# A change to a kernel

A Trainium2 kernel in raw Bass. Each change is traced through the code before it is run; then its result is given, and at the end why.

## The inputs

From the reference program:

~~~python
D_MODEL = 1024
BATCH = 1
SEQ = 1024
DEPTH = 1
GRID_W = 64
CTX_LEN = 256
MLA_HEADS = 8
QK_NOPE = 128
QK_ROPE = 64
V_DIM = 128
Q_LORA = 384
KV_LORA = 256
ROPE_BASE = 10000.0
ROPE_PAIRS = QK_ROPE // 4
Q_BLOCK = 128
ATTN_SCALE = (QK_NOPE + QK_ROPE) ** -0.5
MLA_WIDTH = MLA_HEADS * V_DIM
ML_HEADS = 4
ML_INNER = 1024
ML_HEAD_DIM = ML_INNER // ML_HEADS
QKV_BLOCK = 4
QKV_NBLK = ML_INNER // QKV_BLOCK
CONV_W = 5
CHUNK = 128
N_EXPERTS = 16
EXPERT_FF = 1024
CAP_FACTOR = 2
EPS = 1e-6
IN_SIZES = (Q_LORA, KV_LORA, QK_ROPE, ML_INNER, ML_INNER, D_MODEL, D_MODEL)
IN_DIM = Q_LORA + KV_LORA + QK_ROPE + 2 * ML_INNER + 2 * D_MODEL
DEPTH_2 = 2
D_MIX = D_MODEL
W_F = D_MIX // 4
W_ATT = D_MIX // 4
W_CONV = D_MIX // 4
W_POOL = D_MIX // 4
HEAD_DIM = 64
N_HEADS = W_ATT // HEAD_DIM
N_KV_HEADS = N_HEADS // 2
GQA = N_HEADS // N_KV_HEADS
KV_DIM = N_KV_HEADS * HEAD_DIM
ATT_SCALE = HEAD_DIM ** -0.5
ROPE_FREQS = HEAD_DIM // 4
ROPE_THETA = 10000.0
F_HEADS = 4
def setup_inputs(seed=0):
    out = dict(first_inputs(seed))
    for name, value in second_inputs(seed + 1).items():
        if name != "x":
            out[name + "_2"] = value
    return out
def setup_inputs(seed=0):
    import zlib
    import numpy as np
    out = dict(_drawn_inputs(seed))
    spreads = {}
    factors = {'ctx': 5.923,
     'c_ctx': 4.805,
     'b_mod': 3.984,
     'norm1': 8.0,
     'q_norm': 8.0,
     'w_uq': 4.228,
     'kv_norm': 8.0,
     'conv_b': 8.0,
     'ml_norm': 8.0,
     'ml_skip': 8.0,
     'norm2': 8.0,
     'final_norm': 2.93,
     'ctx_2': 8.0,
     'c_ctx_2': 6.458,
     'b_mod_2': 2.769,
     'q_gain_2': 23.506,
     'k_gain_2': 23.594,
     'conv_b_2': 42.648,
     'pool_scale_2': 10.571}
    for name, (base, spread) in spreads.items():
        noise = np.random.default_rng([zlib.crc32(name.encode()), seed]).standard_normal(out[name].shape)
        drawn = base * np.exp(spread * noise) if base else spread * noise
        out[name] = __import__('jax').numpy.asarray(drawn.astype(out[name].dtype))
    for name, factor in factors.items():
        out[name] = (out[name] * factor).astype(out[name].dtype)
    return out
~~~

## The kernel

This version passes the check below. Parts that the changes do not touch are left out, as marked.

~~~python
from contextlib import ExitStack
import numpy as np
import concourse.bass as bass
from concourse import mybir
F32 = mybir.dt.float32
FR = mybir.dt.float32r
I32 = mybir.dt.int32
U32 = mybir.dt.uint32
ALU = mybir.AluOpType
ACT = mybir.ActivationFunctionType
AX = mybir.AxisListType
ds = bass.ds
P = 128
BANK = 512
D = 1024
KD = D // P
N_LAT, N_CTX = 1024, 256
N_ALL = N_CTX + N_LAT
LT, CT = N_LAT // P, N_CTX // P
NT = LT + CT
EPS = 1e-6
# ... lines 22 to 31 left out
N_EXP, FF = 16, 1024
CAP = 2 * N_LAT // N_EXP
FT = FF // P
PA_NORM1, PA_QN, PA_KVN, PA_CB, PA_MLN, PA_SKIP, PA_CW, PA_BM = 0, 8, 11, 13, 21, 29, 37, 77
PB_C, PB_NORM, PB_PS, PB_CB, PB_CW, PB_QG, PB_KG = 0, 32, 48, 52, 56, 68, 70
D_IN2 = 2816
H2, KVH, HD = 4, 2, 64
ATT2_SCALE = HD ** -0.5
T_Q, T_K, T_V, T_ZA, T_UF, T_ZF, T_B, T_C, T_H, T_ZC, T_UP, T_ZP = 0, 2, 3, 4, 6, 8, 10, 12, 14, 16, 18, 20
def tables():
# ... lines 42 to 55 left out
    inv = (10000.0 ** (-np.arange(16, dtype=f) / f(16))).astype(f)
# ... lines 57 to 61 left out
    for n, name in ((N_LAT, "lat"), (N_CTX, "ctx")):
# ... lines 63 to 65 left out
        norm = 1.0 / np.sqrt(n * 64.0)
# ... lines 67 to 72 left out
        for i, w in enumerate((2, 4, 8, 16)):
            left, right = w // 2, w - 1 - w // 2
# ... lines 75 to 85 left out
class Phase(ExitStack):
# ... lines 87 to 89 left out
    def sb(self, name, shape, dt=F32, side=None):
        return self.enter_context(self.nc.sbuf_tensor(f"{self.tag}_{name}", shape, dt, side=side))
    def ps(self, name, shape, dt=F32):
        return self.enter_context(self.nc.psum_tensor(f"{self.tag}_{name}", shape, dt))
    def sem(self, name):
        self.sems.append(self.nc.alloc_semaphore(f"{self.tag}_{name}"))
        return self.sems[-1]
# ... lines 97 to 103 left out
        self.eng, self.sem, self.n, self.base = eng, sem, 0, 0
# ... lines 105 to 108 left out
def accumulate(nc, out, pairs):
    last = len(pairs) - 1
    for n, (lhsT, rhs) in enumerate(pairs):
        mm = nc.tensor.matmul(out, lhsT, rhs, start=n == 0, stop=n == last)
    return mm
def rows(ap):
    return ap.rearrange("(r p) -> r p", p=P)
def spread(ap, parts=P):
# ... lines 117 to 145 stand in the diff
                pool.memset(raw[:], 0.0).then_inc(zero, 1)
                pool.memset(g.ones[:], 1.0)
                pool.memset(g.pick[:], 0.0).then_inc(zero, 1)
                pool.wait_ge(zero, 2)
                pool.memset(g.pick[:, 32:33], 1.0).then_inc(picked, 1)
# ... lines 151 to 178 stand in the diff
                sp.dma_start(g.bg[:], spread(io["b_gate"])).then_inc(rest_in, 16)
                sp.wait_ge(scaled, 1)
                sp.dma_start(g.bd_dram.rearrange("t p q n -> p q t n"), bd[:]).then_inc(stored, 16)
                sp.wait_ge(stored, 16)
# ... lines 183 to 200 stand in the diff
                        pe.wait_ge(copied, n - 1)
                    for k in range(4):
# ... lines 203 to 208 stand in the diff
                    accumulate(nc, pw[:, t * 16:t * 16 + 16], [(bdt[:, q, t, :], wg[:, q * KD + t, :]) for q in (0, 1)])
# ... lines 210 to 228 stand in the diff
                        ins = dve.tensor_tensor(
                            bd[:, q, t, :].rearrange("p (n k) -> p n k", k=4),
# ... lines 231 to 248 stand in the diff
        x = ph.sb("x", [P, NT, D])[:] if scratch is None else \
            scratch[:, 0:NT * D].rearrange("p (t n) -> p t n", n=D)
        y = None if low is None else scratch[:, NT * D:(NT + 2) * D].rearrange("p (j k n) -> p j k n", j=2, k=KD)
# ... lines 252 to 258 stand in the diff
                 "high_done", "low_done")
        gain_done, squared, var_done, root_done, inv_done, xn_done, turned, out_a, out_b, high_done, low_done = (
            ph.sem(n) for n in names)
        def target(n, k):
            col = tiles[n][1]
            return hT[:, k, col:col + P] if low is None else y[:, n % 2, k, :]
# ... lines 265 to 271 stand in the diff
                    prefetch(sp)
            @block.scalar
            def _(act):
                def squares(m):
                    act.wait_ge(x_in[m], 16)
                    for n in (2 * m, 2 * m + 1):
                        ins = act.activation(junk[:, n % 2], x[:, n, :], ACT.Square, accum_out=total[:, n:n + 1])
# ... lines 279 to 295 stand in the diff
                        ins.then_inc(out_a, 1)
                        if low is not None:
                            act.wait_ge(out_a, n + 1)
                            act.wait_ge(out_b, n + 1)
                            col = tiles[n][1]
                            act.activation(hT[:, :, col:col + P], y[:, n % 2], ACT.Copy).then_inc(high_done, 1)
# ... lines 302 to 309 left out
            def _(dve):
                def scale_rows(m):
                    dve.wait_ge(squared, m + 1)
                    pair = slice(2 * m, 2 * m + 2)
                    dve.tensor_scalar(var[:, pair], total[:, pair], 1.0 / D, EPS, ALU.mult, ALU.add).then_inc(var_done, 1)
                    dve.wait_ge(root_done, m + 1)
                    dve.reciprocal(inv[:, pair], root[:, pair]).then_inc(inv_done, 1)
                    dve.wait_ge(inv_done, m + 1)
                    for n in (2 * m, 2 * m + 1):
                        dve.tensor_scalar(x[:, n, :], x[:, n, :], inv[:, n:n + 1], None, ALU.mult).then_inc(xn_done, 1)
                for s in range(2):
# ... lines 321 to 344 stand in the diff
                    for k in range(KD):
                        mm = pe.transpose(tp[:, n % SLOTS, k // 4, (k % 4) * P:(k % 4 + 1) * P],
                                          x[:, n, k * P:(k + 1) * P], g.ident[:])
                    mm.then_inc(turned, 1)
HALF_RING, HIGH_RING, QUARTERS = 4, 3, 3
PAD = TAPS // 2
W_PAD = N_ALL + 3 * PAD
OFF_CTX, OFF_LAT = PAD, 2 * PAD + N_CTX
def padded(c):
    return OFF_CTX + c * P if c < CT else OFF_LAT + (c - CT) * P
# ... lines 355 to 373 stand in the diff
    slot = m % HALF_RING
    if name == "kr":
        for side in range(2):
            sp.dma_start(g.raw[:, slot, :, side * ROPE:(side + 1) * ROPE], view[:, :, COL_KR:COL_KR + ROPE]
                         ).then_inc(g.raw_in[slot], 8 * 2)
    else:
        col = FIRST_COL[name] + t * P
        sp.dma_start(g.raw[:, slot], view[:, :, col:col + P]).then_inc(g.raw_in[slot], 16)
# ... lines 382 to 384 left out
def mod_source(io, n):
    src, at, _ = MOD_BLOCKS[n]
# ... lines 387 to 391 left out
def project_first(nc, g):
    io = g.io
    KH = KD // 2
    n_out = W_PAD - 2 * PAD
    with Phase(nc, "in") as ph:
        raw, raw_in = g.raw, g.raw_in
        wh, wl = ph.sb("wh", [P, HIGH_RING, KH, P], FR), ph.sb("wl", [P, HIGH_RING, KH, P], FR)
        ssq = ph.sb("ssq", [P, N_LAT])
        ssk = ph.sb("ssk", [P, N_ALL])
        sqt = ph.sb("sqt", [P, W_PAD])
        kr = ph.sb("kr", [P, N_ALL])
        xm = ph.sb("xm", [P, W_PAD])
        cv, xc = sqt, ssk
# ... lines 405 to 411 stand in the diff
        ps = ph.ps("ps", [P, 2, 3, BANK])
        ex = ph.ps("ex", [P, BANK])
        gacc = ph.ps("gacc", [P, BANK])
        freed = [ph.sem(f"freed{j}") for j in range(2)]
        w_got = [ph.sem(f"w_got{j}") for j in range(QUARTERS)]
        names = ("high", "low", "used", "ex_full", "ex_dve", "ex_act", "cs_in", "zeroed", "sq_taken", "sums_ready",
# ... lines 418 to 420 left out
        (high, low, used, ex_full, ex_dve, ex_act, cs_in, zeroed, sq_taken, sums_ready, root_ready, lat_done,
         kpe_ready, kpe_high, tap, conv_done, xc_done, gated, x_out, s1_done, s1_out, so_out, so_ready, bias_in, bias_used,
         quarter, mod_ready, row_out, row_ready, dve_step, gates_full, grow_ready, gt_full, mul_step) = (
            ph.sem(n) for n in names)
        chunks_of = lambda name: ALL_CHUNKS if name in ("kv", "kr", "xm") else LAT_CHUNKS
        n_tiles = len(FIRST)
# ... lines 427 to 433 stand in the diff
        def lat_of(i):
            return ps[:, i % 2, 0:2, :].rearrange("p c n -> p (c n)")
        def multiplied(eng, i):
            eng.wait_ge(used, 2 * i + 2)
        def evicted(eng, tile):
            eng.wait_ge(freed[AT[tile] % 2], AT[tile] // 2 + 1)
        with nc.Block() as block:
            @block.sync
            def _(sp):
# ... lines 443 to 455 left out
                at = 0
                for u in range(QUARTERS):
                    quarter_in(u)
                for i, (name, t) in enumerate(FIRST):
                    for m in (2 * i + HALF_RING, 2 * i + HALF_RING + 1):
# ... lines 461 to 467 stand in the diff
            def _(pool):
                pool.memset(bias[:], 0.0).then_inc(zeroed, 1)
                for a in (0, OFF_CTX + N_CTX, OFF_LAT + N_LAT):
                    pool.memset(xm[:, a:a + PAD], 0.0).then_inc(zeroed, 1)
# ... lines 472 to 486 left out
                for i, (name, t) in enumerate(FIRST):
# ... lines 488 to 496 left out
                    if name == "xm":
                        pool.wait_ge(xc_done, t + 1)
                        pool.dma_start(g.xm_dram[t], xm[:]).then_inc(x_out, 16)
                        pool.dma_start(g.xc_dram[t], xc[:]).then_inc(x_out, 16)
                for sem, n in ((s1_out, 16 * KD), (so_out, 16 * KD), (x_out, 32 * KD), (row_out, 32 * len(MOD_BLOCKS))):
                    pool.wait_ge(sem, n)
            @block.tensor
            def _(pe):
                def multiply(i):
# ... lines 506 to 508 left out
                    for h in range(2):
                        slot = (2 * i + h) % HIGH_RING
                        pe.wait_ge(low, 2 * i + h + 1)
# ... lines 512 to 521 left out
                def sum_squares(n):
# ... lines 523 to 526 left out
                    accumulate(nc, ex[:, 0:cn], [(g.ones[:], src)]).then_inc(ex_full, 1)
                def rotate(n):
                    c0, cn = LAT_CHUNKS[n]
                    pe.wait_ge(ex_dve, len(sums) + n)
                    accumulate(nc, ex[:, 0:cn], [(g.rot[:], kr[:, c0:c0 + cn])]).then_inc(ex_full, 1)
                def mod_rows(n):
                    pe.wait_ge(mod_ready, n + 1)
                    if n:
# ... lines 535 to 541 stand in the diff
                    for c, (c0, cn) in enumerate(ALL_CHUNKS):
                        a = padded(c0 // P)
                        out = gacc[32 * c:32 * c + 16, 0:cn]
# ... lines 545 to 575 left out
            def _(act):
                def high_part(m):
                    if m < 2 * n_tiles:
# ... lines 579 to 581 left out
                        act.activation(wh[:, m % HIGH_RING], raw[:, m % HALF_RING], ACT.Copy).then_inc(high, 1)
                def squares(i, m, dst):
                    if m:
                        act.wait_ge(sq_taken, m)
                    for cols, src in pieces(i):
                        act.activation(dst[:, cols.start - dst_at(m):cols.stop - dst_at(m)], src, ACT.Copy)
                    for cols, src in pieces(i):
                        ins = act.activation(sqt[:, cols], src, ACT.Square)
                    ins.then_inc(freed[i % 2], 1)
# ... lines 591 to 632 left out
                def roots():
                    act.wait_ge(sums_ready, 2)
                    act.activation(ssq[:], ssq[:], ACT.Sqrt).then_inc(root_ready, 1)
                    act.activation(ssk[:], ssk[:], ACT.Sqrt).then_inc(root_ready, 1)
# ... lines 637 to 639 left out
                def row(n):
                    act.wait_ge(ex_full, RMS_USES + n + 1)
                    if n:
                        act.wait_ge(row_out, 32 * n)
                    act.activation(mrow[:], ex[0:64, :], ACT.Copy).then_inc(ex_act, 1)
                    act.wait_ge(ex_act, n + 1)
                    col = mod_source(io, n)[2]
                    for s in range(2):
                        act.dma_start(g.modrow[s:s + 1, col:col + BANK], mrow[32 * s:32 * s + 1, :]).then_inc(row_out, 16)
                for m in range(HIGH_RING):
                    high_part(m)
                for i, (name, t) in enumerate(FIRST):
                    high_part(2 * i + HIGH_RING)
                    evict(i)
                    high_part(2 * i + HIGH_RING + 1)
                    if i >= 1 and FIRST[i - 1][0] == "xm":
# ... lines 656 to 662 stand in the diff
                            row(n)
                for n in range(len(MOD_BLOCKS)):
                    if block_at[n] >= n_tiles:
                        row(n)
                act.wait_ge(gated, KD)
                act.wait_ge(bias_used, len(MOD_BLOCKS))
# ... lines 669 to 671 left out
            def _(dve):
                step = Steps(dve, dve_step)
                mstep = Steps(dve, mul_step)
                def low_part(m):
                    if m < 2 * n_tiles:
                        dve.wait_ge(high, m + 1)
                        dve.tensor_tensor(wl[:, m % HIGH_RING], raw[:, m % HALF_RING], wh[:, m % HIGH_RING].bitcast(F32),
                                          ALU.subtract).then_inc(low, 1)
                def mod_quarter(u):
                    n, q = divmod(u, 4)
                    blk, conds = min(MOD_BLOCKS[n][0], 1), MOD_BLOCKS[n][2]
# ... lines 683 to 693 stand in the diff
                                                           bias[:] if q == 0 and k == 0 else a, ALU.mult, ALU.add)
                            mstep.n += 1
# ... lines 696 to 702 left out
                def variances(a, b):
                    for n in range(a, b):
                        q, (c0, cn) = sums[n]
                        dve.wait_ge(ex_full, n + 1)
# ... lines 707 to 723 left out
                def key_rope():
                    dve.wait_ge(cs_in, 32)
                    t1 = sqt[:, 0:N_LAT]
                    for n, (c0, cn) in enumerate(LAT_CHUNKS):
                        a = c0 - N_CTX
                        dve.wait_ge(ex_full, len(sums) + n + 1)
# ... lines 730 to 737 left out
                def conv(t):
# ... lines 739 to 741 left out
                    for tp in range(TAPS):
# ... lines 743 to 746 left out
                        else:
                            dve.wait_ge(tap, t * (TAPS - 1) + tp)
                            dve.scalar_tensor_tensor(cv[:, 0:n_out], src, cw, cv[:, 0:n_out], ALU.mult,
                                                     ALU.add).then_inc(tap if tp < TAPS - 1 else conv_done, 1)
                for m in range(HIGH_RING):
                    low_part(m)
                done = 0
                for i, (name, t) in enumerate(FIRST):
                    low_part(2 * i + HIGH_RING)
                    low_part(2 * i + HIGH_RING + 1)
                    if i == AT["kr", 0]:
                        variances(0, 2)
                    if i == AT["z", 0]:
                        variances(2, 5)
                    if i == AT["gml", 0]:
# ... lines 762 to 769 stand in the diff
                    for u in range(done, quarters_by(i)):
                        mod_quarter(u)
                    done = quarters_by(i)
# ... lines 773 to 780 left out
def attention(nc, g):
    io = g.io
    with Phase(nc, "att") as ph:
# ... lines 784 to 835 left out
        with nc.Block() as block:
# ... lines 837 to 855 left out
            def _(pool):
                def gate(head, j, first):
# ... lines 858 to 950 left out
            def _(act):
# ... lines 952 to 954 left out
                def exp(head, t):
                    act.wait_ge(bias_ready, head * LT + t + 1)
                    act.activation(p[:, t % 2, :], sc[:, t % 2].rearrange("p b n -> p (b n)")[:, 0:N_ALL], ACT.Exp,
                                   bias=st[:, t % 2, 1:2], scale=ATT_SCALE,
                                   accum_out=st[:, t % 2, 2:3]).then_inc(exped, 1)
# ... lines 960 to 1006 left out
            def _(dve):
# ... lines 1008 to 1022 left out
                def low(head, n, order, lo, hi):
# ... lines 1024 to 1060 left out
def gate_rows(nc, g):
    io = g.io
    with Phase(nc, "gro") as ph:
# ... lines 1064 to 1073 left out
        tp = ph.ps("tp", [P, 2, BANK])
        loaded, cleared, rev_done, cat_done = ph.sem("loaded"), ph.sem("cleared"), ph.sem("rev_done"), ph.sem("cat_done")
        turned, copied, dve_step, act_step = ph.sem("turned"), ph.sem("copied"), ph.sem("dve_step"), ph.sem("act_step")
# ... lines 1077 to 1180 left out
def mlstm(nc, g):
    io = g.io
    with Phase(nc, "mls") as ph:
        xc = ph.sb("xc", [P, 2, 2, N_ALL])
        xm = ph.sb("xm", [P, 2, 2, W_PAD])
# ... lines 1186 to 1204 left out
        S, H, U = sb_, hb, ub
# ... lines 1206 to 1234 left out
        with nc.Block() as block:
# ... lines 1236 to 1353 left out
            def _(dve):
# ... lines 1355 to 1357 left out
                with dve.Fori(0, ML_HEADS // 2) as i:
# ... lines 1359 to 1361 left out
                    for j in range(2):
# ... lines 1363 to 1369 left out
                        for u in range(NT):
# ... lines 1371 to 1393 left out
                            if u >= CT:
# ... lines 1395 to 1405 left out
                                for d in range(2):
                                    c = tile_of(u, d) - CT
                                    dst = g.hs[:, c, ds(head * DH, DH)]
                                    first = u - CT < LT // 2
# ... lines 1410 to 1417 left out
    io = g.io
# ... lines 1419 to 1424 left out
def readout(nc, g):
    io = g.io
    with Phase(nc, "rdo") as ph:
# ... lines 1428 to 1431 left out
        tp = ph.ps("tp", [P, 2, 2, BANK])
        names = ("squared", "var_done", "root_done", "inv_done", "scaled", "turned", "out", "skipped", "gated", "merged")
        squared, var_done, root_done, inv_done, scaled, turned, out, skipped, gated, merged = (ph.sem(n) for n in names)
# ... lines 1435 to 1493 left out
    io = g.io
# ... lines 1495 to 1499 left out
        junk = ph.sb("junk", [P, D])
        st = ph.sb("st", [P, 2, 8])
        pr = ph.sb("pr", [P, 2, N_EXP])
        acc = ph.ps("acc", [P, 2, 2, BANK])
        tp = ph.ps("tp", [P, 2, BANK])
        lg = ph.ps("lg", [P, BANK])
        at = ph.ps("at", [P, BANK])
        x_in = [ph.sem(f"x_in{j}") for j in range(2)]
        stored = [ph.sem(f"stored{j}") for j in range(2)]
        multiplied, x1_done, squared, var_done, root_done = (ph.sem(n) for n in (
            "multiplied", "x1_done", "squared", "var_done", "root_done"))
        h2_done, turned, h2t_done, logits, nmax, exped, aff, aff_t, aff_c, dve_step = (ph.sem(n) for n in (
            "h2_done", "turned", "h2t_done", "logits", "nmax", "exped", "aff", "aff_t", "aff_c", "dve_step"))
# ... lines 1513 to 1617 left out
UNITS = 12 * N_EXP
# ... lines 1619 to 1626 left out
    src = g.io[name][e].rearrange("(u k p) n -> u p k n", p=P, k=2)
# ... lines 1628 to 1634 left out
        zero = ph.sb("zero", [P, D])
        tp = ph.ps("tp", [P, BANK])
        dve_step, found, turned, cleared, stored = (ph.sem(n) for n in (
            "dve_step", "found", "turned", "cleared", "stored"))
# ... lines 1639 to 1671 left out
        raw, raw_in = g.raw, g.raw_in
# ... lines 1673 to 1679 left out
        gate_ps, up_ps, tp, dn = (ph.ps(n, [P, 2, BANK]) for n in ("gate", "up", "tp", "dn"))
# ... lines 1681 to 1891 left out
    io = g.io
# ... lines 1893 to 1896 left out
        junk = ph.sb("junk", [P, 2, D])
        st = ph.sb("st", [P, LT, 4])
        loaded = ph.sem("loaded")
        x_in = [ph.sem(f"x_in{n}") for n in range(LT)]
        names = ("x2_done", "squared", "var_done", "root_done", "out_done", "dve_step", "stored")
        x2_done, squared, var_done, root_done, out_done, dve_step, stored = (ph.sem(n) for n in names)
# ... lines 1903 to 1943 left out
ORDER = (T_Q, T_Q + 1, T_K, T_V, T_C, T_H, T_C + 1, T_H + 1, T_B, T_B + 1, T_ZC, T_ZC + 1, T_UP, T_UP + 1, T_ZP, T_ZP + 1,
         T_UF, T_UF + 1, T_ZA, T_ZA + 1, T_ZF, T_ZF + 1)
Q_AT, K_AT, V_AT, UF_AT, ZF_AT, ZA_AT, N_PARTS = 0, 2, 3, 4, 6, 8, 10
# ... lines 1947 to 1952 left out
def project_in(nc, g, l, last, streams):
    io = g.io
# ... lines 1955 to 1960 left out
    with Phase(nc, f"pr{l}") as ph:
        raw, raw_in = g.raw, g.raw_in
# ... lines 1963 to 1968 left out
        ps = ph.ps("ps", [P, 2, 3, BANK])
        ex = ph.ps("ex", [P, 2, BANK])
# ... lines 1971 to 1983 left out
        turned = {T_Q: 4, T_Q + 1: 6, T_K: 8}
# ... lines 1985 to 1993 left out
        with nc.Block() as block:
# ... lines 1995 to 2150 left out
            def _(dve):
# ... lines 2152 to 2210 left out
                def rope(tile):
                    at = K_AT if tile == T_K else Q_AT + tile - T_Q
# ... lines 2213 to 2286 left out
def attention_2(nc, g, l, last, prefetch):
    with Phase(nc, f"at{l}") as ph:
        raw = ph.sb("raw", [P, N_ALL])
# ... lines 2290 to 2295 left out
        total, inv = ph.sb("total", [P, 4]), ph.sb("inv", [P, 4])
# ... lines 2297 to 2303 left out
        scored, maxed, bias_ready, exped, inv_ready, raw_in, high, low, y_done, cleared, y_turned = (
# ... lines 2305 to 2321 left out
        with nc.Block() as block:
# ... lines 2323 to 2392 left out
            def _(act):
                def exp(n):
                    h, q0, keys = items[n]
                    act.wait_ge(bias_ready, n + 1)
                    act.activation(p[:, n % 2, 0:keys], sc[:, n % 2].rearrange("p b n -> p (b n)")[:, 0:keys], ACT.Exp,
                                   bias=st[:, n % 2, 1:2], scale=g.rq[:, q0 // P, h:h + 1],
                                   accum_out=total[:, n % 4:n % 4 + 1]).then_inc(exped, 1)
# ... lines 2400 to 2473 left out
def fourier(nc, g, l, streams):
    with Phase(nc, f"f{l}") as ph:
        turned = ph.sb("turned", [P, 2, 2, BANK])
# ... lines 2477 to 2625 left out
def project_out(nc, g, l, jobs):
    io = g.io
    with Phase(nc, f"po{l}") as ph:
        w = g.wo
        gate = ph.sb("gate", [P, 2, D])
        x = ph.sb("x", [P, 2, D])
        y = ph.sb("y", [P, 2, D])
        acc = ph.ps("acc", [P, 2, 2, BANK])
        loaded = ph.sem("loaded")
        x_in = [ph.sem(f"x_in{j}") for j in range(2)]
        stored = [ph.sem(f"stored{j}") for j in range(2)]
# ... lines 2637 to 2639 left out
        with nc.Block() as block:
# ... lines 2641 to 2667 left out
            def _(dve):
                dve.wait_ge(loaded, 32)
                for n, (_, _, s, _) in enumerate(tiles):
                    j = n % 2
                    dve.wait_ge(multiplied, n + 1)
                    if n >= 2:
                        dve.wait_ge(stored[j], 16 * (n // 2))
                    dve.tensor_tensor(y[:, j, :], acc[:, j].rearrange("p c n -> p (c n)"), gate[:, s, :],
                                      ALU.mult).then_inc(y_done, 1)
                    dve.wait_ge(x_in[j], 16 * (n // 2 + 1))
# ... lines 2678 to 2680 left out
    io = g.io
    for i, (name, _, n) in enumerate(reversed(streams)):
# ... lines 2683 to 2701 left out
                g.raw = pw.sb("raw", [P, HALF_RING, KD // 2, P])
# ... lines 2703 to 2727 left out
def program(nc, io, out):
    g = Shared()
    g.io, g.out = io, out
    with ExitStack() as whole:
        def sb(name, shape, stack=whole, dt=F32, tag="g", side=None):
            return stack.enter_context(nc.sbuf_tensor(f"{tag}_{name}", shape, dt, side=side))
        def dram(name, shape, dt=F32):
            return nc.dram_tensor("g_" + name, shape, dt).ap()
        g.ident, g.rev, g.ones, g.block64, g.rot = (sb(n, [P, P]) for n in ("ident", "rev", "ones", "block64", "rot"))
        g.causal = sb("causal", [P, 2, P])
        g.pa = sb("pa", [P, P])
        g.pb = sb("pb", [P, P])
        g.mod1 = sb("mod1", [P, 2, 16])
        g.c2 = sb("c2", [P, 2, KD, 2])
        g.pick = sb("pick", [P, 32 + P])
# ... lines 2743 to 2751 left out
        g.x1 = dram("x1", [N_LAT, D])
        g.h2 = dram("h2", [N_LAT, D])
        g.moe = dram("moe", [N_LAT, D])
# ... lines 2755 to 2760 stand in the diff
                g.gts = sb("gts", [P, NT, 16], first)
                with ExitStack() as att:
                    g.ql = sb("ql", [P, QL, N_LAT], att)
# ... lines 2764 to 2766 left out
                    with Phase(nc, "iw") as iw:
                        g.hT, g.hT_low = (iw.sb(n, [P, KD, N_ALL], FR) for n in ("h_high", "h_low"))
                        g.raw = iw.sb("raw", [P, HALF_RING, KD // 2, P])
                        g.raw_in = [iw.sem(f"raw_in{m}") for m in range(HALF_RING)]
# ... lines 2771 to 2781 stand in the diff
                    g.gidx = sb("gidx", [P, N_EXP], moe, U32, side="right")
                    g.yT = sb("yT", [P, HEADS, N_LAT], first, side="right")
                    attention(nc, g)
                g.cols = sb("cols", [P, ML_HEADS, NT, 6, 2], first)
# ... lines 2786 to 2796 left out
                g.raw = wts.sb("raw", [P, RING, 2, D])
# ... lines 2798 to 2815 left out
    arrays, io = {}, {}
    def give(name, a):
        arrays[f"in_{name}"] = a
        io[name] = nc.dram_tensor(f"in_{name}", a.shape, mybir.dt.from_np(a.dtype), kind="ExternalInput").ap()
# ... lines 2820 to 2828 left out
~~~

## The check

Each version is built for the chip and then run in the instruction-level simulator with its race detector on. The run must end, and the outputs must be finite and agree with the reference within bounds. A version can fail by a data race, a semaphore race, a deadlock, NaN or inf, wrong values, a read of memory that it has not written, or a refusal by the build. The simulator fills memory that was never written with NaN and refuses most reads of bytes that still belong to an earlier tile.

## Change 1, to the kernel above

~~~diff
--- before.py
+++ after.py
@@ -117,29 +117,39 @@
     return bass.AP(tensor=ap.tensor, offset=ap.offset, ap=[[0, parts]] + [list(x) for x in ap.ap])
 def modulation(nc, g):
     io = g.io
+    NB = 4
     with Phase(nc, "mod") as ph:
+        craw = ph.sb("craw", [32, P])
         raw = ph.sb("raw", [P, 2, P])
-        w = [ph.sb(f"w{j}", [P, KD, BANK]) for j in range(4)]
+        w = [ph.sb(f"w{j}", [P, KD, BANK]) for j in range(NB)]
         c4 = ph.sb("c4", [P, 4, KD])
         dense = ph.sb("dense", [P, 3, KD, 4])
         block4 = ph.sb("block4", [P, P])
         wg = ph.sb("wg", [P, 3 * KD, 16])
         bd = ph.sb("bd", [P, 3, KD, P])
         bdt = ph.sb("bdt", [P, 3, KD, P])
+        mrow = ph.sb("mrow", [2, NB * BANK])
+        junk = ph.sb("junk", [P, 2, D])
+        total, var, root, inv = (ph.sb(n, [P, NT]) for n in ("total", "var", "root", "inv"))
+        x = g.scratch[:, 0:NT * D].rearrange("p (t n) -> p t n", n=D)
         tp = ph.ps("tp", [P, 2, BANK])
         acc = ph.ps("acc", [P, BANK])
+        row = ph.ps("row", [P, 2, BANK])
         ps = ph.ps("ps", [P, 2, BANK])
         pw = ph.ps("pw", [P, BANK])
-        names = ("ident_in", "par_in", "par_t", "par_c", "zero", "act_c", "dve_c", "mod_full", "gate_in", "built", "turned",
-                 "copied", "folded", "scaled", "stored", "rest_in", "picked")
-        (ident_in, par_in, par_t, par_c, zero, act_c, dve_c, mod_full, gate_in, built, turned, copied, folded, scaled, stored,
-         rest_in, picked) = (ph.sem(n) for n in names)
-        w_in = [ph.sem(f"w_in{j}") for j in range(4)]
-        n_par = [0]
+        names = ("ident_in", "c_in", "par_in", "c_turned", "par_t", "par_c", "zero", "act_c", "dve_c", "row_full", "row_copied",
+                 "mod_full", "gate_in", "built", "turned", "copied", "folded", "scaled", "stored", "rest_in", "picked",
+                 "squared", "var_done", "root_done", "inv_done")
+        (ident_in, c_in, par_in, c_turned, par_t, par_c, zero, act_c, dve_c, row_full, row_copied, mod_full, gate_in, built,
+         turned, copied, folded, scaled, stored, rest_in, picked, squared, var_done, root_done, inv_done) = (
+            ph.sem(n) for n in names)
+        w_in = [ph.sem(f"w_in{j}") for j in range(NB)]
+        x_in = [ph.sem(f"x_in{n}") for n in range(NT // 2)]
+        pairs = [(io["ctx"], t) for t in range(CT // 2)] + [(io["x"], t) for t in range(LT // 2)]
         first = [(io["norm1"], 8), (io["q_norm"], 3), (io["kv_norm"], 2), (io["conv_b"], 8), (io["ml_norm"], 8),
                  (io["ml_skip"], 8), (io["conv_w"], 40), (io["b_mod"][0:2 * D], 16)]
-        second = [(io["c"], 8), (io["c_ctx"], 8), (io["c_2"], 8), (io["c_ctx_2"], 8),
-                  (io["norm_g_2"], 16), (io["pool_scale_2"], 4), (io["conv_b_2"], 4), (io["conv_w_2"], 12)]
+        second = [(io["norm_g_2"], 16), (io["pool_scale_2"], 4), (io["conv_b_2"], 4), (io["conv_w_2"], 12)]
+        N_PAR = len(first) + len(second) + 8
         with nc.Block() as block:
             @block.gpsimd
             def _(pool):
@@ -151,28 +161,27 @@
             @block.sync
             def _(sp):
                 wv = io["w_mod"].rearrange("(k p) n -> p k n", p=P)
+                def block_in(j):
+                    sp.dma_start(w[j][:], wv[:, :, j * BANK:(j + 1) * BANK]).then_inc(w_in[j], 16)
+                def pair_in(n):
+                    src, t = pairs[n]
+                    sp.dma_start(x[:, 2 * n:2 * n + 2, :], src[2 * t * P:2 * (t + 1) * P, :].rearrange(
+                        "(t p) n -> p t n", p=P)).then_inc(x_in[n], 16)
+                for n, name in enumerate(("c", "c_ctx", "c_2", "c_ctx_2")):
+                    sp.dma_start(craw[n * KD:(n + 1) * KD, :], rows(io[name])).then_inc(c_in, 16)
                 sp.dma_start(g.ident[:], io["t_ident"]).then_inc(ident_in, 16)
-                sp.dma_start(w[0][:], wv[:, :, 0:BANK]).then_inc(w_in[0], 16)
-                sp.wait_ge(zero, 1)
-                for side, group in ((1, second), (0, first)):
-                    at = 0
-                    for ap, n in group:
-                        sp.dma_start(raw[at:at + n, side, :], rows(ap)).then_inc(par_in, 16)
-                        at += n
-                        n_par[0] += 1
-                    if side:
-                        for l in range(2):
-                            for half in (0, HD):
-                                for at, gain in ((PB_QG, io["q_gain_2"]), (PB_KG, io["k_gain_2"])):
-                                    sp.dma_start(raw[at + l:at + l + 1, 1, half:half + HD],
-                                                 gain[l:l + 1, :]).then_inc(par_in, 16)
-                                    n_par[0] += 1
-                        for j in range(1, 4):
-                            sp.dma_start(w[j][:], wv[:, :, j * BANK:(j + 1) * BANK]).then_inc(w_in[j], 16)
+                for j in range(2):
+                    block_in(j)
+                sp.dma_start(block4[:], io["t_block4"]).then_inc(gate_in, 16)
+                sp.dma_start(wg[:], io["w_gate"].rearrange("(t p) n -> p t n", p=P)).then_inc(gate_in, 16)
                 for q, name in enumerate(["w_qblk", "w_kblk", "w_vblk"]):
                     sp.dma_start(dense[:, q], io[name].rearrange("(t n) j k -> (n j) t k", t=KD)).then_inc(gate_in, 16)
-                sp.dma_start(block4[:], io["t_block4"]).then_inc(gate_in, 16)
-                sp.dma_start(wg[:], io["w_gate"].rearrange("(t p) n -> p t n", p=P)).then_inc(gate_in, 16)
+                pair_in(0)
+                block_in(2)
+                pair_in(1)
+                block_in(3)
+                for n in range(2, len(pairs)):
+                    pair_in(n)
                 for dst, name in ((g.rev, "rev"), (g.block64, "block64"), (g.rot, "rot")):
                     sp.dma_start(dst[:], io["t_" + name]).then_inc(rest_in, 16)
                 sp.dma_start(g.causal[:], io["t_causal"].rearrange("d s t -> s d t")).then_inc(rest_in, 16)
@@ -183,18 +192,27 @@
                 sp.wait_ge(rest_in, 80)
             @block.tensor
             def _(pe):
+                def product(j):
+                    pe.wait_ge(w_in[j], 16)
+                    if j >= 2:
+                        pe.wait_ge(row_copied, j - 1)
+                    accumulate(nc, row[0:2, j % 2, :], [(g.c2[:, 0, k, :], w[j][:, k, :]) for k in range(KD)]).then_inc(row_full, 1)
+                def columns(j):
+                    pe.wait_ge(row_copied, j + 1)
+                    for n in range(4):
+                        at = 4 * j + n
+                        mm = pe.transpose(acc[:, 2 * at:2 * at + 2], mrow[:, at * P:(at + 1) * P], g.ident[0:2, 0:2])
+                    return mm
                 pe.wait_ge(ident_in, 16)
-                pe.wait_ge(par_in, 16 * n_par[0])
+                pe.wait_ge(c_in, 64)
+                pe.transpose(tp[:, 0, 0:32], craw[:], g.ident[0:32, 0:32]).then_inc(c_turned, 1)
+                pe.wait_ge(dve_c, 4)
+                product(0)
+                pe.wait_ge(par_in, 16 * N_PAR)
                 for side in range(2):
-                    pe.transpose(tp[:, side, 0:P], raw[:, side, :], g.ident[:]).then_inc(par_t, 1)
-                pe.wait_ge(dve_c, 4)
-                for j in range(4):
-                    pe.wait_ge(w_in[j], 16)
-                    for n in range(4):
-                        at = 2 * (4 * j + n)
-                        mm = accumulate(nc, acc[:, at:at + 2], [(w[j][:, k, n * P:(n + 1) * P], g.c2[:, 0, k, :])
-                                                                for k in range(KD)])
-                mm.then_inc(mod_full, 1)
+                    pe.transpose(tp[:, 1, side * P:(side + 1) * P], raw[:, side, :], g.ident[:]).then_inc(par_t, 1)
+                product(1)
+                columns(0)
                 pe.wait_ge(built, 1)
                 for n in range(6):
                     if n >= 2:
@@ -203,6 +221,8 @@
                         q, t = divmod(4 * n + k, KD)
                         mm = pe.transpose(ps[:, n % 2, k * P:(k + 1) * P], bd[:, q, t, :], g.ident[:])
                     mm.then_inc(turned, 1)
+                product(2)
+                columns(1)
                 pe.wait_ge(copied, 6)
                 pe.wait_ge(gate_in, 80)
                 for t in range(KD):
@@ -210,19 +230,53 @@
                 for t in range(KD):
                     mm = accumulate(nc, pw[:, (KD + t) * 16:(KD + t) * 16 + 16], [(bdt[:, 2, t, :], wg[:, 2 * KD + t, :])])
                 mm.then_inc(folded, 1)
+                product(3)
+                columns(2)
+                columns(3).then_inc(mod_full, 1)
             @block.scalar
             def _(act):
-                act.wait_ge(par_c, 2)
-                act.activation(c4[:].rearrange("p a k -> p (a k)"), g.pb[:, PB_C:PB_C + 32], ACT.Silu).then_inc(act_c, 1)
+                def squares(m):
+                    act.wait_ge(x_in[m], 16)
+                    for n in (2 * m, 2 * m + 1):
+                        ins = act.activation(junk[:, n % 2], x[:, n, :], ACT.Square, accum_out=total[:, n:n + 1])
+                    ins.then_inc(squared, 1)
+                    act.wait_ge(var_done, m + 1)
+                    act.activation(root[:, 2 * m:2 * m + 2], var[:, 2 * m:2 * m + 2], ACT.Sqrt).then_inc(root_done, 1)
+                act.wait_ge(zero, 1)
+                for side, group, at in ((0, first, 0), (1, second, PB_NORM)):
+                    for ap, n in group:
+                        act.dma_start(raw[at:at + n, side, :], rows(ap)).then_inc(par_in, 16)
+                        at += n
+                for l in range(2):
+                    for half in (0, HD):
+                        for at, gain in ((PB_QG, io["q_gain_2"]), (PB_KG, io["k_gain_2"])):
+                            act.dma_start(raw[at + l:at + l + 1, 1, half:half + HD], gain[l:l + 1, :]).then_inc(par_in, 16)
+                act.wait_ge(c_turned, 1)
+                act.activation(c4[:].rearrange("p a k -> p (a k)"), tp[:, 0, 0:32], ACT.Silu).then_inc(act_c, 1)
+                for m in range(len(pairs)):
+                    squares(m)
             @block.vector
             def _(dve):
-                for side, dst in enumerate((g.pa, g.pb)):
-                    dve.wait_ge(par_t, side + 1)
-                    dve.tensor_copy(dst[:], tp[:, side, 0:P]).then_inc(par_c, 1)
+                def scale_rows(m):
+                    dve.wait_ge(squared, m + 1)
+                    pair = slice(2 * m, 2 * m + 2)
+                    dve.tensor_scalar(var[:, pair], total[:, pair], 1.0 / D, EPS, ALU.mult, ALU.add).then_inc(var_done, 1)
+                    dve.wait_ge(root_done, m + 1)
+                    dve.reciprocal(inv[:, pair], root[:, pair]).then_inc(inv_done, 1)
+                    dve.wait_ge(inv_done, m + 1)
+                    for n in (2 * m, 2 * m + 1):
+                        dve.tensor_scalar(x[:, n, :], x[:, n, :], inv[:, n:n + 1], None, ALU.mult)
+                def row_out(j):
+                    dve.wait_ge(row_full, j + 1)
+                    dve.tensor_copy(mrow[:, j * BANK:(j + 1) * BANK], row[0:2, j % 2, :]).then_inc(row_copied, 1)
                 dve.wait_ge(act_c, 1)
                 for blk in range(2):
                     for s in range(2):
                         dve.tensor_copy(g.c2[:, blk, :, s], c4[:, 2 * blk + s, :]).then_inc(dve_c, 1)
+                row_out(0)
+                for side, dst in enumerate((g.pa, g.pb)):
+                    dve.wait_ge(par_t, 2)
+                    dve.tensor_copy(dst[:], tp[:, 1, side * P:(side + 1) * P]).then_inc(par_c, 1)
                 dve.wait_ge(gate_in, 80)
                 for q in range(3):
                     for t in range(KD):
@@ -231,18 +285,28 @@
                             dense[:, q, t:t + 1, :].to_broadcast([P, 32, 4]),
                             block4[:].rearrange("p (n k) -> p n k", k=4), ALU.mult)
                 ins.then_inc(built, 1)
-                dve.wait_ge(mod_full, 1)
-                av = acc[:, 0:32].rearrange("p (n s) -> p n s", s=2)
-                for s in range(2):
-                    dve.tensor_tensor(g.mod1[:, s, :], av[:, :, s], g.pa[:, PA_BM:PA_BM + 16], ALU.add)
+                row_out(1)
                 for n in range(6):
                     dve.wait_ge(turned, n + 1)
                     dve.tensor_copy(bdt[:].rearrange("p q t n -> p (q t n)")[:, n * BANK:(n + 1) * BANK],
                                     ps[:, n % 2, :]).then_inc(copied, 1)
                 dve.tensor_scalar(bd[:, 1], bd[:, 1], DH ** -0.5, None, ALU.mult).then_inc(scaled, 1)
+                scale_rows(0)
+                row_out(2)
+                scale_rows(1)
                 dve.wait_ge(folded, 1)
                 dve.tensor_copy(g.wg2[:].rearrange("p t n -> p (t n)"), pw[:, 0:32 * KD])
-def normed_transposed(nc, g, tag, segments, norm, mod, at_shift, at_scale, hT, low=None, scratch=None, prefetch=None):
+                scale_rows(2)
+                row_out(3)
+                scale_rows(3)
+                dve.wait_ge(par_c, 2)
+                dve.wait_ge(mod_full, 1)
+                av = acc[:, 0:32].rearrange("p (n s) -> p n s", s=2)
+                for s in range(2):
+                    dve.tensor_tensor(g.mod1[:, s, :], av[:, :, s], g.pa[:, PA_BM:PA_BM + 16], ALU.add)
+                scale_rows(4)
+def normed_transposed(nc, g, tag, segments, norm, mod, at_shift, at_scale, hT, low=None, scratch=None, prefetch=None,
+                      normed=False):
     with Phase(nc, tag) as ph:
         tiles = [(s, col + t * P) for _, pairs, s, col in segments for t in range(2 * pairs)]
         pairs = [(src, t) for src, n, _, _ in segments for t in range(n)]
@@ -252,7 +316,7 @@
         junk = ph.sb("junk", [P, 2, D])
         total, var, root, inv = (ph.sb(n, [P, NT]) for n in ("total", "var", "root", "inv"))
         gain = ph.sb("gain", [P, 2, KD])
-        SLOTS = 4
+        SLOTS, ACT_K = 4, 4
         tp = ph.ps("tp", [P, SLOTS, 2, BANK])
         x_in = [ph.sem(f"x_in{n}") for n in range(len(pairs))]
         names = ("gain_done", "squared", "var_done", "root_done", "inv_done", "xn_done", "turned", "out_a", "out_b",
@@ -265,7 +329,7 @@
         with nc.Block() as block:
             @block.sync
             def _(sp):
-                for n, (src, t) in enumerate(pairs):
+                for n, (src, t) in enumerate([] if normed else pairs):
                     sp.dma_start(x[:, 2 * n:2 * n + 2, :], src[2 * t * P:2 * (t + 1) * P, :].rearrange(
                         "(t p) n -> p t n", p=P)).then_inc(x_in[n], 16)
                 if prefetch is not None:
@@ -279,17 +343,18 @@
                     ins.then_inc(squared, 1)
                     act.wait_ge(var_done, m + 1)
                     act.activation(root[:, 2 * m:2 * m + 2], var[:, 2 * m:2 * m + 2], ACT.Sqrt).then_inc(root_done, 1)
-                squares(0)
+                if not normed:
+                    squares(0)
                 act.wait_ge(gain_done, 2)
                 for m in range(len(pairs)):
-                    if m + 1 < len(pairs):
+                    if m + 1 < len(pairs) and not normed:
                         squares(m + 1)
                     for n in (2 * m, 2 * m + 1):
                         s = tiles[n][0]
                         act.wait_ge(turned, n + 1)
                         if low is not None and n >= 2:
                             act.wait_ge(low_done, n - 1)
-                        for k in range(4):
+                        for k in range(ACT_K):
                             ins = act.activation(target(n, k), tp[:, n % SLOTS, 0, k * P:(k + 1) * P], ACT.Identity,
                                                  bias=mod[:, s, at_shift + k:at_shift + k + 1],
                                                  scale=gain[:, s, k:k + 1])
@@ -321,24 +386,26 @@
                     dve.scalar_tensor_tensor(gain[:, s, :], mod[:, s, at_scale:at_scale + KD], 1.0, norm,
                                              ALU.add, ALU.mult).then_inc(gain_done, 1)
                 dve.wait_ge(gain_done, 2)
-                scale_rows(0)
+                if not normed:
+                    scale_rows(0)
                 for m in range(len(pairs)):
-                    if m + 1 < len(pairs):
+                    if m + 1 < len(pairs) and not normed:
                         scale_rows(m + 1)
                     for n in (2 * m, 2 * m + 1):
                         s = tiles[n][0]
                         dve.wait_ge(turned, n + 1)
                         if low is not None and n >= 2:
                             dve.wait_ge(low_done, n - 1)
-                        for k in range(4, KD):
-                            ins = dve.tensor_scalar(target(n, k), tp[:, n % SLOTS, 1, (k - 4) * P:(k - 3) * P],
+                        for k in range(ACT_K, KD):
+                            ins = dve.tensor_scalar(target(n, k), tp[:, n % SLOTS, k // 4, k % 4 * P:(k % 4 + 1) * P],
                                                     gain[:, s, k:k + 1], mod[:, s, at_shift + k:at_shift + k + 1],
                                                     ALU.mult, ALU.add)
                         ins.then_inc(out_b, 1)
             @block.tensor
             def _(pe):
                 for n in range(len(tiles)):
-                    pe.wait_ge(xn_done, n + 1)
+                    if not normed:
+                        pe.wait_ge(xn_done, n + 1)
                     if n >= SLOTS:
                         pe.wait_ge(out_a, n - SLOTS + 1)
                         pe.wait_ge(out_b, n - SLOTS + 1)
@@ -355,19 +422,29 @@
 def first_order():
     order = [("q", m) for m in range(QL)] + [("kv", m) for m in range(KL)] + [("kr", 0)]
     gate = [(name, t) for t in range(KD) for name in ("z", "gml", "gmla")]
-    order += gate[0:3]
+    order += gate[0:4]
     for t in range(KD):
-        order += [("xm", t)] + gate[3 + 2 * t:5 + 2 * t]
-    return order + gate[3 + 2 * KD:]
+        order += [("xm", t)] + gate[4 + 2 * t:6 + 2 * t]
+    return order + gate[4 + 2 * KD:]
 FIRST = first_order()
 AT = {tile: i for i, tile in enumerate(FIRST)}
 FIRST_COL = {"q": 0, "kv": COL_KV, "xm": COL_XM, "z": COL_Z, "gml": COL_GML, "gmla": COL_GMLA}
 MOD_BLOCKS = [(0, n, (0,)) for n in range(4, 12)] + [(1, n, (0, 1)) for n in range(6)] + \
     [(2, n, (0, 1) if n < 4 else (0,)) for n in range(6)]
 N_QUARTERS = 4 * len(MOD_BLOCKS)
+def quarter_counts():
+    done, out = 0, []
+    for i, (name, _) in enumerate(FIRST):
+        if i < 4:
+            done += 2
+        elif i >= AT["xm", 0]:
+            done += 1 if name == "xm" else 4 if done < 26 or i >= len(FIRST) - 4 else 3
+        out.append(min(done, N_QUARTERS))
+    return out
+QUARTERS_BY = quarter_counts()
+assert QUARTERS_BY[-1] == N_QUARTERS
 def quarters_by(i):
-    n = min(8, 2 * (i + 1)) + sum(1 if FIRST[k][0] == "xm" else 3 for k in range(10, i + 1))
-    return N_QUARTERS if i == len(FIRST) - 1 else min(N_QUARTERS, n)
+    return QUARTERS_BY[i]
 def first_half(sp, g, m):
     name, t = FIRST[m // 2]
     view = g.io["w_in"].rearrange("(h k p) n -> h p k n", p=P, h=2)[m % 2]
@@ -405,7 +482,8 @@
         sz, sg, so = (ph.sb(n, [P, N_LAT]) for n in ("sz", "sg", "so"))
         cos, sin = ph.sb("cos", [P, N_LAT]), ph.sb("sin", [P, N_LAT])
         mw = ph.sb("mw", [P, QUARTERS, 2, BANK])
-        acc = ph.sb("acc", [P, 2, 2, BANK])
+        acc_tile = ph.sb("acc", [P, 2, 2, BANK])
+        accs = [acc_tile[:, 0], acc_tile[:, 1], ssq[:].rearrange("p (s n) -> p s n", s=2)]
         bias = ph.sb("bias", [P, BANK])
         mrow = ph.sb("mrow", [64, BANK])
         grow = bias[0:96, :]
@@ -427,7 +505,7 @@
         sums = [(0, c) for c in LAT_CHUNKS] + [(1, c) for c in ALL_CHUNKS]
         RMS_USES = len(sums) + len(LAT_CHUNKS)
         block_end = [next(i for i in range(n_tiles) if quarters_by(i) >= 4 * (n + 1)) for n in range(len(MOD_BLOCKS))]
-        block_at = [max(e + 1, AT["z", 0] + 4) for e in block_end]
+        block_at = [max(e + 2, AT["z", 0] + 5) for e in block_end]
         def pieces(i):
             ctx = [(slice(0, N_CTX), ps[:, i % 2, 2, 0:N_CTX])] if len(chunks_of(FIRST[i][0])) == 3 else []
             return ctx + [(slice(N_CTX, N_ALL), ps[:, i % 2, 0:2, :].rearrange("p c n -> p (c n)"))]
@@ -461,7 +539,7 @@
                         if m < 2 * n_tiles:
                             sp.wait_ge(low, m - HALF_RING + 1)
                             first_half(sp, g, m)
-                    for u in range(quarters_by(i - 1) if i else 0, quarters_by(i)):
+                    for u in range(quarters_by(i - 2) if i >= 2 else 0, quarters_by(i - 1) if i else 0):
                         if u + QUARTERS < N_QUARTERS:
                             quarter_in(u + QUARTERS)
             @block.gpsimd
@@ -535,7 +613,7 @@
                         pe.wait_ge(ex_act, n)
                     else:
                         pe.wait_ge(ex_dve, RMS_USES)
-                    accumulate(nc, ex[:], [(g.pick[:, 32 * (1 - s):32 * (1 - s) + P], acc[:, n % 2, s, :]) for s in MOD_BLOCKS[n][2]]).then_inc(
+                    accumulate(nc, ex[:], [(g.pick[:, 32 * (1 - s):32 * (1 - s) + P], accs[n % 3][:, s, :]) for s in MOD_BLOCKS[n][2]]).then_inc(
                         ex_full, 1)
                 def gates(t):
                     pe.wait_ge(xc_done, t + 1)
@@ -656,7 +734,7 @@
                         silu(FIRST[i - 1][1])
                     if i == AT["z", 0] + 1:
                         roots()
-                    if i == AT["xm", 0]:
+                    if i == AT["z", 1]:
                         key_high()
                     for n in range(len(MOD_BLOCKS)):
                         if block_at[n] == i:
@@ -683,11 +761,11 @@
                     dve.wait_ge(w_got[u % QUARTERS], 16 * (u // QUARTERS + 1))
                     if q == 0:
                         dve.wait_ge(bias_in, 16 * (n + 1))
-                        if n >= 2:
-                            dve.wait_ge(ex_full, RMS_USES + n - 1)
+                        if n >= 3:
+                            dve.wait_ge(ex_full, RMS_USES + n - 2)
                     for k in range(2):
                         for s in conds:
-                            a = acc[:, n % 2, s, :]
+                            a = accs[n % 3][:, s, :]
                             if len(conds) == 1 or s == 0:
                                 mstep.eng.wait_ge(mul_step, mstep.n) if mstep.n else None
                             ins = dve.scalar_tensor_tensor(a, mw[:, u % QUARTERS, k, :], g.c2[:, blk, 2 * q + k, s:s + 1],
@@ -762,8 +840,9 @@
                         key_rope()
                     if i == AT["gmla", 0]:
                         normalise_q()
+                    if i == AT["z", 1]:
                         normalise_kv()
-                    if i == AT["xm", 0] + 1:
+                    if i == AT["xm", 0]:
                         key_low()
                     if name == "xm":
                         conv(t)
@@ -2755,6 +2834,8 @@
         g.xa = dram("xa", [N_LAT, D])
         g.xb = dram("xb", [N_LAT, D])
         g.xcb = dram("xcb", [N_CTX, D])
+        scr = ExitStack()
+        g.scratch = sb("scratch", [P, (NT + 2) * D], scr, side="right")
         modulation(nc, g)
         with ExitStack() as moe:
             with ExitStack() as first:
@@ -2771,11 +2852,10 @@
                         def first_halves(sp):
                             for m in range(HALF_RING):
                                 first_half(sp, g, m)
-                        with ExitStack() as scr:
-                            scratch = sb("scratch", [P, (NT + 2) * D], scr)
+                        with scr:
                             normed_transposed(nc, g, "n1", [(io["ctx"], CT // 2, 1, 0), (io["x"], LT // 2, 0, N_CTX)],
-                                              g.pa[:, PA_NORM1:PA_NORM1 + KD], g.mod1, 0, KD, g.hT, g.hT_low, scratch,
-                                              prefetch=first_halves)
+                                              g.pa[:, PA_NORM1:PA_NORM1 + KD], g.mod1, 0, KD, g.hT, g.hT_low, g.scratch,
+                                              prefetch=first_halves, normed=True)
                         project_first(nc, g)
                     g.affT = sb("affT", [N_EXP, N_LAT], moe, side="right")
                     g.gval = sb("gval", [P, N_EXP], moe, side="right")
~~~

### Trace

1. Hunks in order.
 - `modulation`: adds `craw`, `mrow`, `junk`, `total/var/root/inv`, `x` over `g.scratch`, PSUM `row`, and semaphores `c_in`, `c_turned`, `row_full`, `row_copied`, `squared`, `var_done`, `root_done`, `inv_done`, `x_in`. Parameter loads move to the ACT queue. The modulation product becomes row-shaped and is transposed back. The row norm of x moves here.
 - `normed_transposed`: `normed` skips loads, squares, scaling and the `xn_done` wait; `ACT_K` = 4.
 - `first_order`, `quarter_counts`: new tile order and quarter schedule.
 - `project_first`: three accumulators, the third over `ssq`; `block_at` and the sync refill are one tile later; `normalise_kv`, `key_high` and `key_low` move.
 - `program`: `g.scratch` is allocated on the right before `modulation` and released after `n1`.

2. PSUM in `modulation`: `tp` 2, `acc` 1, `row` 2, `ps` 2, `pw` 1, which is 8 of 8 banks. Added SBUF is scratch 12·1024·4 = 48 KiB, `mrow` 8 KiB, `junk` 8 KiB and about 1 KiB more. With `w` at 64 KiB and `bd`, `bdt` at 24 KiB, the phase is near 156 KiB plus globals of several KiB, under about 208 KiB. In `iw` the scratch only changes side.

3. Conditioning vectors. Four 8-row loads fill `craw` and give `c_in` 64. `pe.transpose(tp[:, 0, 0:32], craw[:], g.ident[0:32, 0:32])` puts vector n, row k in column 8n+k, the layout that `c4` "p a k" needs. Silu waits `c_turned`, and `c2` is built after `act_c`. ACT's reader is on bank 0 while the parameter transposes go to `tp` bank 1.

4. Does `N_PAR` match? 8 + 4 + 8 = 20 loads, 320 increments. Rows: `first` covers 0 to 92 with b_mod at 77 = `PA_BM`; `second` starts at 32 and runs to 68; gains go to 68 to 71. Rows 0 to 31 of side 1 stay zero from the memset that `act.wait_ge(zero, 1)` covers. Both sides land in `tp` bank 1 and DVE waits `par_t` 2 before either copy, so PE is no longer writing that bank.

5. Product. lhsT `g.c2[:, 0, k, :]` is [128, 2] and rhs is [128, 512], so out is [2, 512], one bank. Trip j=0 writes bank 0, j=1 bank 1. j=2 waits `row_copied` 1 (row 0 copied), j=3 waits 2. `columns(j)` waits `row_copied` j+1 and writes `acc[:, 2at:2at+2]` from a [2, 128] input with a 2×2 identity. These are fp32 transposes that write disjoint columns; the Trainium skill's PSUM page says clearing flags leaves the data, so earlier columns survive. DVE reads `acc` only after `mod_full` on the last transpose, and TensorE completes in order.

6. Could the PE and DVE orders lock? PE: product 0, params, product 1, columns 0, built, six groups of transposes, product 2, columns 1, folds, product 3, columns 2 and 3. DVE: c2, row 0, params, built, row 1, six copies, scaled, scale 0, row 2, scale 1, folded, scale 2, row 3, scale 3, mod_full, scale 4. PE at `columns(0)` needs row 0, which DVE does before anything further. The six groups of transposes need `copied`, which comes after row 1, already produced by product 1. `folded` needs product 2 and columns 1, with rows 0 and 1 already out. `columns(3)` needs row 3, done before DVE's `mod_full` wait. No cycle.

7. Norm loop. ACT `squares(m)` waits `x_in[m]`, increments `squared`, then waits `var_done` m+1; DVE answers in m order 0 to 4, and there are 1 + 4 = 5 pairs. Each DVE stage waits on its predecessor's semaphore, including `inv_done`. The scaling of x in place follows `squared`, so ACT has read it. ACT's other duties (parameter loads, Silu) precede the loop, and none waits on a later DVE step.

8. With `normed`, who orders the final DVE writes of x before PE's transposes in `n1`? They sit in a different Block, and `g.mod1` crosses the same Block end, with no increment of its own, to its readers in `n1`. The view of x in `n1` is the same `scratch[:, 0:NT * D]` layout, ctx tiles first. `y` lies past it, at `NT * D`. Remaining waits: `turned`, `out_a`, `out_b`, `gain_done`, `high_done`, `low_done` all still have their increments. `k // 4, k % 4` for k in 4 to 7 gives bank 1, columns 0 to 3, as before.

9. Allocation order: scratch is the printed right-side allocation, freed by `with scr:` before `affT`, `gval`, `gidx` and `yT` go on the right. Lines 2764 to 2766 are left out. `n1` closes before `scr`.

10. Order: 38 tiles; z0=6, gml0=7, gmla0=8, z1=9, xm0=10, xm1=13, xm7=31. Gates: 4 + 16 + 4 = 24. Quarters: 2, 4, 6, 8 for tiles 0 to 3, 8 through tile 9, then 9, 13, 17, 18, 22, 26, 27, 30, 33, …, 68 at 33, 72, 76, 80 at 36, 80. The assertion holds.

11. Three accumulators: block n first waits `ex_full` ≥ 7 + n − 2, which is the completion of `mod_rows(n-3)`, the last reader of that slot. Is that producer early enough? Block ends 1, 3, 11, 12, 14, … give `block_at` 11, 11, 13, 14, 16, 17, 19, …, 37, 38. n=3 starts at DVE tile 11 and needs `mod_rows(0)` at PE tile 11. That needs only `mod_ready` 1 from tile 1, and `multiply(11)` needs `low` 24, issued by DVE at tile 10. n=10 starts at 22 and needs rows 7 at 20; n=19 starts at 36 and needs rows 16 at 35. All are met.

12. Is `ssq` still live? `roots` is at tile 7 and `normalise_q` on DVE at tile 8. The first write of `accs[2]` is u=8 at DVE tile 10, on the same queue. [128, 1024] splits into [2, 512]. `xc` aliases `ssk`, not `ssq`, and `normalise_kv` at 9 precedes conv(0) at 10, which must precede xc. The body of `normalise_q` is left out.

13. Sync refill. At sync tile i+1 the refills behind tile i's quarters are issued. DVE tile i uses at most four; the fourth is `by(i-1)+3`, refilled after the first is used. Sync at i+1 first waits `low` 2i+4, while DVE issues `low` up to 2i+5 before its quarters. At i=36 quarter 79 comes from sync tile 37, range 76 to 80, where no half load remains. Every u up to 76 is covered. No lock.

14. Moves: `key_high` stays at index 9 (old xm0 = 9) and `key_low` at 10. ACT at tile 9 issues `high_part(22)` before `key_high`, so DVE's tile-9 `low_part(22)` is not held.

15. Forecast: no fault found. The riskiest access is the third accumulator over `ssq`; `normalise_q` at tile 8, the `tap` waits of conv(0) ahead of u=8 at tile 10, and the `ex_full` wait for reuse, close it. The left-out bias loads and PE index tests remain as residual risk.

Verdict before the run: it passes the check (chance of passing: 82 in 100).

### Result

The version passed the check. It also gave the right result on a Trainium2 chip.

## Why change 1 passed

A near version failed with a data race:

~~~text
PsumBankConflict: PSUM bank conflict (core 0): DVE READ(mod_tp) and the earlier PE WRITE(mod_tp) both use PSUM bank 1, partitions 0-31, and nothing orders them: the earlier instruction is PE instruction #11 and engine DVE is only synchronized with PE instructions through #10.
Prior Instruction I-104 :  PE Matmult out=[dt.float32@mod_tp_set+640:[[1024, 128], [1, 128]]] in=[dt.float32@g_ident_set:[[128, 128], [1, 128]], dt.float32@mod_raw_set+128:[[256, 128], [1, 128]]] start_tensor_calc=True stop_tensor_calc=True is_transpose=True tile_size=(128, 128) tile_position=(0, 0)  update:S[mod_par_t]++1
[cut]
~~~

From that version to this one:

~~~diff
--- before.py
+++ after.py
@@ -276,5 +276,5 @@
                 row_out(0)
                 for side, dst in enumerate((g.pa, g.pb)):
-                    dve.wait_ge(par_t, side + 1)
+                    dve.wait_ge(par_t, 2)
                     dve.tensor_copy(dst[:], tp[:, 1, side * P:(side + 1) * P]).then_inc(par_c, 1)
                 dve.wait_ge(gate_in, 80)
~~~

The easiest place to break was `tp` bank 1 in `modulation`. The change moved both parameter transposes into one bank: `pe.transpose(tp[:, 1, side * P:(side + 1) * P], raw[:, side, :], g.ident[:]).then_inc(par_t, 1)`, where the old kernel gave each side its own bank, `tp[:, side, 0:P]`. Under the old layout a wait of `side + 1` was enough, because the copy of side 0 and the transpose of side 1 used different banks.

In one bank that wait frees DVE to read columns 0 to 127 while PE still writes columns 128 to 255. The near version kept it. Its message names the pair: DVE READ of `mod_tp` against PE instruction #11, I-104, writing at `mod_tp_set+640`, which is bank 1, column 128, with DVE synchronized only through #10.

`dve.wait_ge(par_t, 2)` puts both transposes before both copies. The rule is in the Trainium skill's PSUM page and in the message: two engines may not touch one bank and quadrant at once, disjoint columns included. The page measures this on trn2 as a hardware error, so the near version would likely be harmful there (not run).

The reuse of the new PSUM tile, `row[0:2, j % 2, :]`, is held by `pe.wait_ge(row_copied, j - 1)`.

The trace in hindsight. The forecast was right. Step 4 decided it: both sides land in bank 1 and DVE waits for `par_t` 2 before either copy.

Step 11 is false in "That needs only `mod_ready` 1 from tile 1": `mod_rows(0)` also waits `pe.wait_ge(ex_dve, RMS_USES)`. Its conclusion stands, because DVE runs `variances` and `key_rope` at tiles 5 to 7, before tile 11.

Steps 12 and 13 leaned on left-out lines: the body of `normalise_q`, the quarter loads. The pass settles those doubts for the simulator; the chip run gave the right result.

To carry over. When a change packs outputs that had separate PSUM banks into one bank, check that the first reader on another engine waits for the last write into that bank and quadrant, or that each later write there waits for that reader; a wait only for the write of its own columns is not enough.
